# A change to a kernel

A Trainium2 kernel in Tile. Each change is traced through the code before it is run; then its result is given, and at the end why.

## The inputs

From the reference program:

~~~python
D_MODEL = 1024
BATCH = 1
SEQ = 1024
DEPTH = 2
DEC_BATCH = 1
DEC_SEQ = 64
PAST_LEN = 512
CHUNK = 64
N_MIXERS = 2
N_ATTN_LAYERS = (DEPTH + 1) // 2
N_SSM_LAYERS = DEPTH // 2
N_HEADS = 16
N_KV_HEADS = 4
HEAD_DIM = D_MODEL // N_HEADS
Q_PER_KV = N_HEADS // N_KV_HEADS
QKV_DIM = (N_HEADS + 2 * N_KV_HEADS) * HEAD_DIM
ROT_DIM = HEAD_DIM // 4
ROPE_THETA = 500000.0
WINDOW = 128
BAND_CHUNKS = WINDOW // CHUNK
GROUP_SIZE = 16
N_GROUPS = D_MODEL // GROUP_SIZE
STATE_DIM = 64
D_FF = 2816
CONV_WIDTH = 3
NORM_EPS = 1e-6
NEG_INF = -1e30
kernel_name = 'swa_sink_s5_convffn_stream_step'
_drawn_inputs = setup_inputs
def setup_inputs(seed: int = 0) -> dict:
    key = jax.random.key(seed)
    ks = iter(jax.random.split(key, 40))
    f32 = jnp.float32
    def nrm(shape, scale=1.0):
        return jax.random.normal(next(ks), shape, f32) * scale
    na, ns = N_ATTN_LAYERS, N_SSM_LAYERS
    win_rows = min(WINDOW, PAST_LEN)
    lam_im = jnp.pi * jnp.arange(STATE_DIM, dtype=f32)[None, None, :] + nrm((ns, N_GROUPS, STATE_DIM), 0.01)
    return {
        'x_prompt': nrm((BATCH, SEQ, D_MODEL)),
        'x_sample': nrm((DEC_BATCH, DEC_SEQ, D_MODEL)),
        'cache_k': nrm((na, DEC_BATCH, win_rows, N_KV_HEADS, HEAD_DIM)),
        'cache_v': nrm((na, DEC_BATCH, win_rows, N_KV_HEADS, HEAD_DIM)),
        'state_ssm_re': nrm((ns, DEC_BATCH, N_GROUPS, STATE_DIM), 0.5),
        'state_ssm_im': nrm((ns, DEC_BATCH, N_GROUPS, STATE_DIM), 0.5),
        'cache_conv': nrm((DEPTH, DEC_BATCH, CONV_WIDTH - 1, 2 * D_FF)),
        'g_pre_mix': 1.0 + nrm((DEPTH, D_MODEL), 0.05),
        'g_post_mix': 1.0 + nrm((DEPTH, D_MODEL), 0.05),
        'g_pre_ffn': 1.0 + nrm((DEPTH, D_MODEL), 0.05),
        'g_post_ffn': 1.0 + nrm((DEPTH, D_MODEL), 0.05),
        'w_qkv': nrm((na, D_MODEL, QKV_DIM), D_MODEL ** -0.5),
        'b_qkv': nrm((na, QKV_DIM), 0.02),
        'attn_sinks': nrm((na, N_HEADS), 0.5),
        'w_o': nrm((na, D_MODEL, D_MODEL), D_MODEL ** -0.5),
        'b_o': nrm((na, D_MODEL), 0.02),
        'ssm_lam_re': -0.5 + nrm((ns, N_GROUPS, STATE_DIM), 0.01),
        'ssm_lam_im': lam_im,
        'ssm_log_dt': jax.random.uniform(next(ks), (ns, N_GROUPS), f32, math.log(1e-3), math.log(1e-1)),
        'ssm_b_re': nrm((ns, N_GROUPS, STATE_DIM, GROUP_SIZE), (2 * GROUP_SIZE) ** -0.5),
        'ssm_b_im': nrm((ns, N_GROUPS, STATE_DIM, GROUP_SIZE), (2 * GROUP_SIZE) ** -0.5),
        'ssm_c_re': nrm((ns, N_GROUPS, GROUP_SIZE, STATE_DIM), (2 * STATE_DIM) ** -0.5),
        'ssm_c_im': nrm((ns, N_GROUPS, GROUP_SIZE, STATE_DIM), (2 * STATE_DIM) ** -0.5),
        'ssm_d': nrm((ns, D_MODEL)),
        'w_glu': nrm((ns, D_MODEL, 2 * D_MODEL), D_MODEL ** -0.5),
        'b_glu': nrm((ns, 2 * D_MODEL), 0.02),
        'w_up': nrm((DEPTH, D_MODEL, 2 * D_FF), D_MODEL ** -0.5),
        'conv_w': nrm((DEPTH, CONV_WIDTH, 2 * D_FF), CONV_WIDTH ** -0.5),
        'conv_b': nrm((DEPTH, 2 * D_FF), 0.02),
        'w_down': nrm((DEPTH, D_FF, D_MODEL), D_FF ** -0.5),
    }
def setup_inputs(seed=0):
    import zlib
    import numpy as np
    out = dict(_drawn_inputs(seed))
    spreads = {}
    factors = {'attn_sinks': 8.0, 'ssm_lam_re': 15.91, 'b_glu': 3.101}
    for name, (base, spread) in spreads.items():
        noise = np.random.default_rng([zlib.crc32(name.encode()), seed]).standard_normal(out[name].shape)
        drawn = base * np.exp(spread * noise) if base else spread * noise
        out[name] = jnp.asarray(drawn.astype(out[name].dtype))
    for name, factor in factors.items():
        out[name] = (out[name] * factor).astype(out[name].dtype)
    return out
~~~

## The kernel

This version passes the check below. Parts that the changes do not touch are left out, as marked.

~~~python
import math
from contextlib import ExitStack, contextmanager
import concourse.bass as bass
import concourse.tile as tile
from concourse import mybir
from concourse._compat import with_exitstack
F32 = mybir.dt.float32
F32R = mybir.dt.float32r
I32 = mybir.dt.int32
AF = mybir.ActivationFunctionType
ALU = mybir.AluOpType
AX = mybir.AxisListType
P = 128
D = 1024
KD = 8
SEQ, DEC, PAST = 1024, 64, 512
T = SEQ + DEC
BLK = [(0, 384), (384, 384), (768, 320)]
DFF = 2816
KF = DFF // P
MAGIC = 0x5F3759DF
AHEAD = 2
LOW = 1500
NC_ = 137
OKT, OBC, OCC, OSN, PRM = 138, 266, 394, 522, 660
HALVES = ((slice(0, 64), slice(64, 128)), (slice(64, 128), slice(0, 64)))
class Core:
    def __init__(self, ctx, tc, a):
        self.ctx, self.tc, self.nc, self.a = ctx, tc, tc.nc, a
        nc = self.nc
        pool = lambda n, **k: ctx.enter_context(tc.tile_pool(name=n, bufs=1, **k))
        self.ready, self.wsrc = [], [("w_qk", 8), ("w_qk", 0), ("w_qk", 1), ("w_v", 0), ("w_v", 1)] + [("w_qk", m) for m in (2, 3, 9, 4, 5, 6, 7)]
        self.wsrc += [("w_o", m) for m in range(KD)]
        for i in range(2):
            for c in range(KF // 2 + 1):
                up = [("w_up", i, m + e) for m in (2 * c, 2 * c + 1) for e in (0, KF)] if c < KF // 2 else []
                down = [("w_down", i, 2 * c - 2 + e) for e in range(2)] if c > 0 else []
                k = 2 if c < KF // 2 - 1 else 4
                self.wsrc += up[:k] + down + up[k:] + [None] * (k == 4 and c < KF // 2)
            if i == 0:
                self.wsrc.append(None)
                self.wsrc += [("w_glu", m + e) for m in range(KD) for e in (0, KD)]
        self.const = pool("const")
        self.wts = pool("wts")
# ... lines 45 to 48 left out
        self.ps = pool("ps", space=bass.MemoryType.PSUM)
        self.dram = pool("dr", space=bass.MemoryType.DRAM)
        jp = self.col_minus_row()
        self.ident = self.const.tile([P, P], F32, name="ident")
        nc.vector.tensor_scalar(self.ident, jp, 0.0, None, op0=ALU.is_equal)
        self.ones = self.const.tile([P, 1], F32, name="ones")
        nc.vector.memset(self.ones, 1.0 / D)
        self.eps = self.const.tile([P, 1], F32, name="eps")
        nc.vector.memset(self.eps, 1e-6)
        pp = a["pp"]
        self.pp = self.const.tile([P, pp.shape[1]], F32, name="ppt")
        nc.sync.dma_start(self.pp, pp)
        self.nsnk = self.const.tile([P, 8], F32, name="nsnk")
        nc.vector.tensor_scalar(self.nsnk, self.pp[:, PPO["snk"]:PPO["snk"] + 8], -1.0, None, op0=ALU.mult)
    def col_minus_row(self):
        jp = self.t4([P, P], "jp", I32)
        self.nc.gpsimd.iota(jp, pattern=[[1, P]], base=0, channel_multiplier=-1)
        return jp
    def bt(self, pool, b, name, dt=F32):
        n = BLK[b][1]
        if b < 2:
            return pool.tile([P, KD, n], dt, name=name, tag=pool.name + "A", bufs=4 if pool is self.blk else 2)
        return pool.tile([P, KD, n], dt, name=name, tag=pool.name + "B", bufs=2 if pool is self.blk else 1)
    def t4(self, shape, name, dt=F32):
        return self.tmp.tile(shape, dt, name=name, tag="t4", bufs=5)
    def big(self, shape, name, dt=F32R):
        return self.wts.tile(shape, dt, name=name, tag="big", bufs=6)
    def order(self, x, first):
        dep = mybir.DependencyInfo(mybir.DependencyClass.NoSync, mybir.DependencyReason.DATA)
        self.tc.add_manual_dep(x.ins, first.ins.name, dep, reason="order")
    @contextmanager
    def later(self, n):
        p = self.tc.cur_priority
        self.tc.cur_priority = p + n
        yield
        self.tc.cur_priority = p
    @contextmanager
    def boundary(self, nsq=2):
        self.nsq = nsq
        with self.tc.tile_pool(name="bd", bufs=1) as self.bd:
            yield
    def n2(self, n, name):
        return self.bd.tile([P, 2, n], F32, name=name, bufs=self.nsq if name == "sqa" else 2)
    def pt(self, shape, name):
        return self.prep.tile(shape, F32, name=name, tag="pt", bufs=2)
    def mm_ps(self, name="mm"):
        return self.ps.tile([P, 512], F32, name=name, tag="mm", bufs=6)
    def sm_ps(self, name, i):
        return self.ps.tile([P, 512], F32, name=name, tag=f"sm{i}", bufs=1)
    @staticmethod
    def staged(units, beside=()):
        live = []
        beside = iter(beside)
        for u in units + [None] * 8:
            if u is not None:
                live.append(u)
            for v in list(reversed(live)):
                if next(v, StopIteration) is StopIteration:
                    live.remove(v)
            next(beside, None)
        for _ in beside:
            pass
    @staticmethod
    def tail_order(n, k):
        return [(m, b) for m in range(n - k) for b in range(3)] + [(m, b) for b in range(3) for m in range(n - k, n)]
    def unit(self, src):
        self.load_ahead(1 + AHEAD)
        x, w = self.ready.pop(0)
        assert x is src or x == src, "order of use"
        return w
    def load_ahead(self, n):
        while len(self.wsrc) and len(self.ready) < n and self.wsrc[0] is not None:
            x = self.wsrc.pop(0)
            self.ready.append((x, self.load_unit(x)))
    def load_unit(self, src):
        nc = self.nc
        ap = self.a[src[0]]
        for i in src[1:]:
            ap = ap[i]
        raw = self.wts.tile([P, D], F32, name="raw", bufs=2)
        nc.sync.dma_start(raw, ap)
        if src[0] == "w_down" and src[2] >= KF - 2:
            w = self.blk.tile([P, 2, D], F32R, name="whl", tag="blkB", bufs=2)
        else:
            w = self.big([P, 2, D], "whl")
        nc.scalar.activation(w[:, 0], raw, AF.Copy)
        nc.vector.tensor_sub(w[:, 1], raw, w[:, 0].bitcast(F32))
        return w
    def mm3(self, out, w, sl, xh, xl, start, stop):
        nc = self.nc
        nc.tensor.matmul(out, w[:, 0, sl], xl, start=start, stop=False)
        nc.tensor.matmul(out, w[:, 0, sl], xh, start=False, stop=False)
        nc.tensor.matmul(out, w[:, 1, sl], xh, start=False, stop=stop)
    def rstd(self, src, n, tag, root, extra=False, bcast=True, first=False, alt=None, pe=False):
        nc = self.nc
        cuts = [(c, min(c + P, n)) for c in range(0, n, P)] + ([(n - P, n)] if extra else [])
        nt = len(cuts)
        st = [self.mm_ps("st")[:, 0:1] for _ in cuts] if pe else None
        acc = None
        for q in range(4):
            sq = self.n2(n, tag)
            xq = src[:, 2 * q:2 * q + 2]
            if first:
                nc.gpsimd.tensor_mul(sq, xq, xq)
            else:
                nc.scalar.activation(sq, xq, AF.Square)
            if pe:
                self.summed = nc.vector.tensor_add(sq[:, 0], sq[:, 0], sq[:, 1])
                for (c, e), o in zip(cuts, st):
                    nc.tensor.matmul(o[:e - c], sq[:, 0, c:e], self.ones, start=q == 0, stop=q == 3)
            elif q:
                nc.vector.tensor_add(acc, acc, sq)
            else:
                acc = sq
        pr = self.sm_ps("pr", int(tag == "sqb") if alt is None else alt)
        if not pe:
            self.summed = nc.vector.tensor_add(acc[:, 0], acc[:, 0], acc[:, 1])
            st = [pr[:, 384 + i:385 + i] for i in range(nt)]
            for (c, e), o in zip(cuts, st):
                nc.tensor.matmul(o[:e - c], acc[:, 0, c:e], self.ones, start=True, stop=True)
        v = self.small.tile([P, 4, 4], F32, name="nv" + tag, bufs=3)
        x, hx, r, t = (v[:, i, :nt] for i in range(4))
        w = n % P
        if pe:
            parts = [(slice(0, e - c), slice(i, i + 1), st[i][:e - c]) for i, (c, e) in enumerate(cuts)]
        else:
            parts = [(slice(0, u), slice(i, j), pr[:u, 384 + i:384 + j])
                     for u, i, j in ((P, 0, n // P), (w, n // P, n // P + 1), (P, n // P + 1, nt)) if u and j > i and j <= nt]
        if w:
            nc.vector.memset(v, 1.0)
        for p, c, o in parts:
            if root:
                nc.scalar.activation(x[p, c], o, AF.Sqrt, bias=self.eps[p])
                nc.vector.tensor_scalar(hx[p, c], o, 1e-6, -0.5, op0=ALU.add, op1=ALU.mult)
            else:
                nc.vector.tensor_scalar(x[p, c], o, 1e-6, None, op0=ALU.add)
        if root:
            nc.vector.reciprocal(r, x)
            self.refine(r, t, hx)
        else:
            self.inv_root(x, hx, r, t)
        for i, (c, e) in enumerate(cuts[:(n + P - 1) // P] if bcast else []):
            w = e - c
            nc.tensor.transpose(pr[:, c:e], r[:w, i:i + 1].to_broadcast([w, P]), self.ident[:w, :w])
        return pr, r
    def refine(self, r, t, hx):
        nc = self.nc
        nc.vector.tensor_mul(t, r, r)
        nc.vector.tensor_mul(t, t, hx)
        nc.vector.scalar_tensor_tensor(r, t, 1.5, r, op0=ALU.add, op1=ALU.mult)
    def inv_root(self, x, hx, r, t):
        nc = self.nc
        ri = r.bitcast(I32)
        nc.vector.tensor_scalar(ri, x.bitcast(I32), 1, None, op0=ALU.logical_shift_right)
        nc.vector.tensor_scalar(hx, x, -0.5, None, op0=ALU.mult)
        nc.vector.tensor_scalar(ri, ri, -1.0, float(MAGIC), op0=ALU.mult, op1=ALU.add)
        for _ in range(3):
            self.refine(r, t, hx)
    def pre_norm(self, xt, b, g, rb, root=True, extra=None):
        nc = self.nc
        t0, n = BLK[b]
        hh, hl = self.bt(self.blk, b, "hh", F32R), self.bt(self.blk, b, "hl", F32R)
        for k in range(KD):
            gk = g[:, k:k + 1]
            nc.scalar.activation(hh[:, k], xt[:, k], AF.Copy, scale=gk)
            nc.vector.scalar_tensor_tensor(hl[:, k], xt[:, k], gk, hh[:, k].bitcast(F32), op0=ALU.mult, op1=ALU.subtract)
        pr, r = self.rstd(xt, n, "sqb", root, bool(extra), first=extra is not None)
        nc.scalar.activation(rb[:, t0:t0 + n], pr[:, :n], AF.Copy)
        return hh, hl, r
    def post_norm(self, y, b, g, xsrc, root, roomy, out=None):
        nc = self.nc
        n = BLK[b][1]
        if out is not None:
            x = self.blk.tile([P, KD, n], F32, name="xl", tag="blkA", bufs=4)
            xs = [x[:, q:q + 2] for q in range(0, KD, 2)]
        else:
            xs = [self.t4([P, 2, n], "xl") if roomy else self.n2(n, "xl") for _ in range(4)]
        for q in range(4):
            nc.sync.dma_start(xs[q], xsrc[:, 2 * q:2 * q + 2])
        pr, _ = self.rstd(y, n, "sqa", root, alt=b % 2 if out is not None or roomy else None)
        def apply(yields=None):
            for q in range(4):
                for k in range(2 * q, 2 * q + 2):
                    x = nc.vector.scalar_tensor_tensor(y[:, k], y[:, k], g[:, k:k + 1], pr[:, :n], op0=ALU.mult, op1=ALU.mult)
                    if yields is not None and k == 4:
                        self.order(x, yields)
                (nc.vector if q % 2 else nc.gpsimd).tensor_add(y[:, 2 * q:2 * q + 2], y[:, 2 * q:2 * q + 2], xs[q])
                if out is not None:
                    nc.sync.dma_start(out[:, 2 * q:2 * q + 2], y[:, 2 * q:2 * q + 2])
        return apply
    def ffn(self, i, h, rb, after, side=None):
        nc, tc, a = self.nc, self.tc, self.a
# ... lines 241 to 244 left out
        cst = self.small.tile([P, 44, 2, 2], F32, name="cst", bufs=1)
        def up_start(m):
            w = self.unit(("w_up", i, m))
            u = self.t4([P, T + 4], "u")
            nc.vector.memset(u[:, 0:2], 0.0)
            c0 = off["cc"] + (i * 44 + m) * 2
            nc.vector.tensor_copy(u[:, SEQ + 2:SEQ + 4], self.pp[:, c0:c0 + 2])
            return w, u
        def up_block(w, u, b):
            t0, n = BLK[b]
            ps = self.mm_ps()
            for k in range(KD):
                self.mm3(ps[:, :n], w, slice(k * P, (k + 1) * P), h[b][0][:, k], h[b][1][:, k], k == 0, k == KD - 1)
            np_ = min(n, SEQ - t0)
            nc.vector.tensor_mul(u[:, t0 + 2:t0 + 2 + np_], rb[:, t0:t0 + np_], ps[:, :np_])
            if np_ < n:
                nc.vector.tensor_mul(u[:, SEQ + 4:], rb[:, SEQ:], ps[:, np_:n])
        def up_tile(m):
            if m in first:
                w, u = first.pop(m)
            else:
                w, u = up_start(m)
                for b in range(3):
                    up_block(w, u, b)
            nc.vector.tensor_copy(cst[:, m], bass.AP(tensor=u.tensor, offset=u[:, SEQ:SEQ + 2].offset,
                                                     ap=[u.ap[0], [T + 2 - SEQ, 2], [1, 2]]))
            t = self.t4([P, T + 2], "t")
            nc.scalar.activation(t, u[:, 0:T + 2], AF.Identity, bias=cb(m), scale=cw(0, m))
            nc.vector.scalar_tensor_tensor(t, u[:, 1:T + 3], cw(1, m), t, op0=ALU.mult, op1=ALU.add)
            nc.vector.scalar_tensor_tensor(t, u[:, 2:T + 4], cw(2, m), t, op0=ALU.mult, op1=ALU.add)
            return t
        def g_tile(f):
            ta = up_tile(f)
            nc.scalar.activation(ta, ta, AF.Gelu_apprx_tanh)
            tb = up_tile(KF + f)
            nc.vector.tensor_mul(ta[:, :SEQ], ta[:, :SEQ], tb[:, :SEQ])
            nc.vector.tensor_mul(ta[:, SEQ + 2:], ta[:, SEQ + 2:], tb[:, SEQ + 2:])
            gp = self.big([P, 2, T], "g")
            for s, d, n in ((0, 0, SEQ), (SEQ + 2, SEQ, DEC)):
                nc.scalar.activation(gp[:, 0, d:d + n], ta[:, s:s + n], AF.Copy)
                nc.vector.tensor_sub(gp[:, 1, d:d + n], ta[:, s:s + n], gp[:, 0, d:d + n].bitcast(F32))
            return gp
        def down(pairs, last):
            ws = [[self.unit(("w_down", i, 2 * c + k)) for k in range(2)] for c, _ in pairs]
            def part(b, js):
                t0, n = BLK[b]
                start = pairs[0][0] == 0
                if start:
                    y[b] = self.bt(self.yp, b, "y")
                src = [(ws[j][k], pairs[j][1][k]) for j in js for k in range(2)]
                for m in range(KD):
                    ps = self.mm_ps()
                    for w, x in src:
                        self.mm3(ps[:, :n], w, slice(m * P, (m + 1) * P), x[:, 0, t0:t0 + n], x[:, 1, t0:t0 + n],
                                 w is src[0][0], w is src[-1][0])
                    if start:
                        nc.scalar.activation(y[b][:, m], ps[:, :n], AF.Copy)
                    else:
                        nc.vector.tensor_add(y[b][:, m], y[b][:, m], ps[:, :n])
            for b in range(3):
                for js in ([range(len(pairs))] if b else [[j] for j in range(len(pairs))]):
                    part(b, js)
                if last:
                    after(b, y[b])
        first = {m: up_start(m) for m in (0, KF, 1)}
        for b in range(3):
            for w, u in first.values():
                up_block(w, u, b)
        prev = None
        for c in range(KF // 2):
            gs = []
            f_ = 2 * c
            for k in range(2):
                gs.append(g_tile(2 * c + k))
                if prev is not None and k == 0 and c < KF // 2 - 1:
                    down([(c - 1, prev)], False)
                for _ in range(1 if f_ + k < 3 else 2):
                    if side is not None:
                        with self.later(LOW):
                            next(side, None)
            prev, prev2 = gs, prev
        nc.gpsimd.dma_start(a["o_conv"][i], cst.rearrange("p m s j -> p (m s j)"))
        if side is not None:
            for _ in side:
                pass
        self.wsrc.pop(0)
        self.load_ahead(2 + AHEAD)
        with self.boundary(3):
            down([(KF // 2 - 2, prev2), (KF // 2 - 1, prev)], True)
    def attention(self, h, rb, after):
        nc, tc, a = self.nc, self.tc, self.a
        off = PPO
        with tc.tile_pool(name="at", bufs=1) as ap:
            kT = ap.tile([P, 2, T + P], F32, name="kT")
            vt = ap.tile([P, 10, 2 * P], F32, name="vt")
            cs = self.big([P, 2, T], "cs", F32)
            bv = self.t4([P, 2 * P], "bv")
            nc.gpsimd.dma_start(cs, a["rope"])
            nc.gpsimd.dma_start(bv, a["b_v"].to_broadcast([P, 2 * P]))
            nc.gpsimd.dma_start(kT[:, :, T:], a["cache_k"])
            nc.gpsimd.dma_start(vt[:, 9], a["cache_v"])
            swap = [i + 8 if i < 8 else i - 8 if i < 16 else i for i in range(32)]
            q = [None] * 3
            def rope_tile(m, dst, ps_of=self.mm_ps):
                w = self.unit(("w_qk", m))
                for b, (t0, n) in enumerate(BLK):
                    ps = ps_of()
                    for k in range(KD):
                        self.mm3(ps[:, :n], w, slice(k * P, (k + 1) * P), h[b][0][:, k], h[b][1][:, k], k == 0, k == KD - 1)
                    x = self.t4([P, 2, n], "rx")
                    bc = off["bqkv"] + m
                    nc.vector.tensor_mul(x[:, 0], rb[:, t0:t0 + n], ps[:, :n])
                    nc.scalar.activation(x[:, 0], x[:, 0], AF.Identity, bias=self.pp[:, bc:bc + 1])
                    nc.vector.stream_shuffle(x[:, 1], x[:, 0], swap)
                    nc.gpsimd.tensor_mul(x[:, 1], x[:, 1], cs[:, 1, t0:t0 + n])
                    nc.vector.tensor_mul(x[:, 0], x[:, 0], cs[:, 0, t0:t0 + n])
                    nc.vector.tensor_add(dst(b), x[:, 0], x[:, 1])
                    yield
# ... lines 363 to 370 left out
            for tt in range(9):
                b = min(tt // 3, 2)
                o = tt * P - BLK[b][0] if tt < 8 else BLK[2][1] - P
                ps = self.mm_ps()
                for k in range(KD):
                    w, s = wv[k // 4], slice((k % 4) * 256, (k % 4) * 256 + 256)
                    hh, hl = h[b][0][:, k, o:o + P], h[b][1][:, k, o:o + P]
                    nc.tensor.matmul(ps[:, :256], hl, w[:, 0, s], start=k == 0, stop=False)
                    nc.tensor.matmul(ps[:, :256], hh, w[:, 0, s], start=False, stop=False)
                    nc.tensor.matmul(ps[:, :256], hh, w[:, 1, s], start=False, stop=k == KD - 1)
                i = tt - 3 * b if tt < 8 else 3
                nc.vector.scalar_tensor_tensor(vt[:, tt], ps[:, :256], h[b][2][:, i:i + 1], bv, op0=ALU.mult, op1=ALU.add)
# ... lines 383 to 390 left out
            def scores(c, p):
                b = min(c // 6, 2)
                t0 = c * 64 - BLK[b][0]
                odd = c == 16 or c % 2 == 1
                nk = 64 * min(c + 1, 3) if c < 16 else 192
# ... lines 396 to 403 left out
                qb = qbs[c % len(qbs)]
                nc.vector.tensor_copy(qb[:64, :, 0], q[b][:64, p * 4:p * 4 + 4, t0:t0 + 64])
                nc.vector.tensor_copy(qb[64:, :, 1], q[b][64:, p * 4:p * 4 + 4, t0:t0 + 64])
                bg = self.big([P, 2, D], "ptT", F32)
                pt = bg[:, 0].rearrange("q (j e k) -> q j e k", j=4, e=4)
# ... lines 409 to 416 left out
                s4 = self.small.tile([P, 5, 4], F32, name="s4", bufs=3)
                mx, nm, sm, es, rr = (s4[:, i] for i in range(5))
                sps = []
                for jj in range(2):
                    ps = self.mm_ps("sps")[:, :2 * nk].rearrange("q (j k) -> q j k", j=2)
                    for j in range(2):
                        nc.tensor.matmul(ps[:, j], qb[:, 2 * jj + j].rearrange("d a q -> d (a q)"), kT[:, p, k0:k0 + nk],
                                         start=True, stop=True)
                    nc.vector.tensor_reduce(mx[:, 2 * jj:2 * jj + 2], ps, axis=AX.X, op=ALU.max)
                    sps.append(ps)
# ... lines 427 to 439 left out
                for i in range(first, 2):
                    ps = self.mm_ps("tps")
                    for j in range(4):
                        nc.tensor.transpose(ps[:, j * P:(j + 1) * P], pt[:, j, 2 * i:2 * i + 2].rearrange("q e k -> q (e k)"),
                                            self.ident)
                    nc.scalar.activation(tT[:, i], ps, AF.Copy)
                yield
                po = self.sm_ps("po", 0)
                for e in range(2):
                    for i in range(first, 2):
                        nc.tensor.matmul(po[64 * e:64 * e + 64, :256],
                                         vt[:, tiles[i], (2 * p + e) * 64:(2 * p + e) * 64 + 64],
                                         tT[:, i].rearrange("k (j a q) -> k a j q", j=4, a=2)[:, e], start=i == first, stop=i == 1)
                pr = po[:, :256].rearrange("d (j q) -> d j q", j=4)
                if p == 0:
                    nc.vector.tensor_copy(q[b][:, 0:4, t0:t0 + 64], pr)
                else:
                    oo = [x[:, 4:8, t0:t0 + 64] for x in oh[b]]
                    nc.scalar.activation(oo[0], pr, AF.Copy)
                    nc.vector.tensor_sub(oo[1], pr, oo[0].bitcast(F32))
            def rest():
                other = lambda: self.sm_ps("gq", 1)
                yield from k_tile(1, other)
                for m in range(4, 8):
                    yield from q_tile(m, other)
            def half():
                for j in range(2):
                    w = self.unit(("w_o", j))
                    for m in range(2 * j, 2 * j + 2):
                        for b, (t0, n) in enumerate(BLK):
                            ps = self.sm_ps("go", 1)
                            for k in range(4):
                                o = (m % 2) * 512 + k * P
                                self.mm3(ps[:, :n], w, slice(o, o + P), oh[b][0][:, k], oh[b][1][:, k], k == 0, k == 3)
                            nc.scalar.activation(q[b][:, m], ps[:, :n], AF.Identity, bias=bo(m))
                            yield
# ... lines 476 to 479 left out
            def whole(m, b, ps):
                t0, n = BLK[b]
                i = 2 + m // 2 if m < 4 else m
                if i not in ws:
                    ws[i] = self.unit(("w_o", i))
                for k in range(4, KD) if m < 4 else range(KD):
                    o = (m % 2) * 512 + k * P - 512 if m < 4 else k * P
                    self.mm3(ps[:, :n], ws[i], slice(o, o + P), oh[b][0][:, k], oh[b][1][:, k], k == 4 * (m < 4), k == KD - 1)
                if m < 4:
                    nc.vector.tensor_add(q[b][:, m], q[b][:, m], ps[:, :n])
                else:
                    nc.scalar.activation(q[b][:, m], ps[:, :n], AF.Identity, bias=bo(m))
# ... lines 492 to 509 left out
        with self.boundary():
            for m, b in self.tail_order(KD, 4):
                if m >= 4 or b >= 1:
                    whole(m, b, self.mm_ps())
                if m == KD - 1:
                    after(b, q[b])
    def ssm_setup(self):
        nc, a = self.nc, self.a
        NG = 64
        self.prm = self.dram.tile([P, NG, PRM], F32, name="prm")
        self.kd = self.dram.tile([NG * 32, 15, 16], F32, name="kd")
        self.sd = self.dram.tile([P, NG, 2, 16], F32, name="sd")
        self.cf = self.const.tile([P, 5, NG], F32, name="cf")
        self.sg = self.const.tile([P, 2], F32, name="sg")
        nc.vector.memset(self.sg[:64, 0:1], -1.0)
        nc.vector.memset(self.sg[64:, 0:1], 1.0)
        nc.vector.memset(self.sg[:64, 1:2], 1.0)
        nc.vector.memset(self.sg[64:, 1:2], -1.0)
    def ssm_small(self):
        nc, a = self.nc, self.a
        V = nc.vector
        NG = 64
        ta = self.prep.tile([P, 4, 2, 138], F32, name="tab").rearrange("p a b c -> p (a b c)")[:, :12 * NG].rearrange("p (a g) -> p a g", a=12)
        tb = self.prep.tile([P, 4, P], F32, name="t2").rearrange("p a b -> p (a b)")[:, :4 * NG].rearrange("p (a g) -> p a g", a=4)
# ... lines 534 to 538 left out
        MUL, ADD, SUB = ALU.mult, ALU.add, ALU.subtract
        def exp(out, x):
            big = 12582912.0 + 127.0
            ts(T1, x, 1.4426950408889634, MUL, big, ADD)
            ts(T2, T1, big, SUB)
            V.scalar_tensor_tensor(T3, T2, -0.693145751953125, x, op0=MUL, op1=ADD)
            V.scalar_tensor_tensor(T3, T2, -1.42860677e-6, T3, op0=MUL, op1=ADD)
            V.tensor_scalar(T1.bitcast(I32), T1.bitcast(I32), 23, None, op0=ALU.logical_shift_left)
            ts(T2, T3, 1.0 / 40320, MUL)
            for k in range(7, 0, -1):
                V.scalar_tensor_tensor(T2, T2, 1.0 / math.factorial(k), T3, op0=ADD, op1=MUL)
            V.scalar_tensor_tensor(out, T2, 1.0, T1, op0=ADD, op1=MUL)
# ... lines 551 to 574 left out
        pr, pi = pw
# ... lines 576 to 620 left out
    def ssm_chunk(self, q):
        nc, a = self.nc, self.a
        G, V = nc.gpsimd, nc.vector
# ... lines 624 to 630 left out
        bc = self.prep.tile([P, 4, 144], F32, name="bc", bufs=1)
        pw = self.prep.tile([P, 4, 2, 16], F32, name="pw")
# ... lines 633 to 638 left out
        t2 = self.prep.tile([P, 4, P], F32, name="t2")
# ... lines 640 to 658 left out
        for e in range(4):
            r = slice(32 * e, 32 * e + 32)
            nc.tensor.matmul(kps[r, 0:16], bb[:, e], ca[:, e], start=True, stop=True)
            nc.tensor.matmul(kps[r, 16:P], bb[:, e], v4(pp)[:, e].rearrange("p i t -> p t i")[:, 0:7], start=True, stop=True)
        kt = self.prep.tile([P, P + 16], F32, name="kt")
        dm = kt[:, P:]
        for e in range(4):
            r = slice(32 * e, 32 * e + 32)
            nc.vector.tensor_mul(dm[r], bc[r, e, 64:80], self.ident[r, 32 * e:32 * e + 16])
        nc.vector.tensor_copy(kt[:, 16:P], kps[:, 16:P])
        nc.vector.tensor_add(kt[:, 0:16], dm, kps[:, 0:16])
        nc.sync.dma_start(self.kd[g0 * 32:g0 * 32 + P, 7:].rearrange("j t i -> j (t i)"), kt[:, 0:P])
        w = t1[:, 1]
        for s in range(8):
            ws = v4(w)[:, :, :, s]
            pk = lambda i: pw[:, :, i, 7 - s:8 - s].to_broadcast([P, 4, 16])
            V.tensor_mul(ws, bb[:, :, :16], pk(0))
            V.tensor_mul(v4(tmp)[:, :, :, s], b2, pk(1))
        V.tensor_add(w, w, tmp)
        wps = self.sm_ps("wps", 1)
        for e in range(4):
            nc.tensor.transpose(wps[:, e * P:e * P + P], w[:, e], self.ident)
        b3 = self.pt([P, 4, P], "b3")
        nc.scalar.activation(b3, wps.rearrange("p (g n) -> p g n", g=4), AF.Copy)
        nc.sync.dma_start(self.prm[:, gs, OBC:OBC + P], b3)
        tab = self.prep.tile([P, 4, 2, 138], F32, name="tab")
# ... lines 685 to 688 left out
        for m in range(7):
            n = 1 << m
            lo, hi = slice(1, n + 1), slice(n + 1, 2 * n + 1)
            pc, psn = (pw[:, :, i, 9 + m:10 + m].to_broadcast([P, 4, n]) for i in range(2))
            tt = t2[:, :, 0:n]
            G.tensor_mul(c[:, :, hi], c[:, :, lo], pc)
# ... lines 695 to 702 left out
    def ssm_toeplitz(self, q):
        nc = self.nc
        tl, tp = self.pt([P, 8, P], "tl"), self.pt([P, 8, P], "tp")
        kd = self.kd
        for s in range(8):
            src = bass.AP(tensor=kd.tensor, offset=kd[8 * q * 32:8 * q * 32 + 1, 7 - s].offset, ap=[[240, 16], [7680, 8], [1, P]])
            dst = tl.rearrange("(j s) g f -> j s g f", s=8)[:, s]
            nc.sync.dma_start(dst, src)
        nc.scalar.activation(tp.rearrange("p g (i t) -> p g i t", i=16), tl.rearrange("p g (t i) -> p g i t", i=16), AF.Copy)
        nc.sync.dma_start(self.prm[:, 8 * q:8 * q + 8, OKT:OKT + P], tp)
    def ssm_prep(self):
        self.prep_ctx = self.tc.tile_pool(name="prep", bufs=1)
# ... lines 715 to 725 left out
    def ssm_bounce(self, xt, b, g):
        nc = self.nc
        t0, n = BLK[b]
        segs = [(0, n, 48 * b)] if b < 2 else [(0, 256, 96), (256, 320, 129)]
        if b == 0:
            self.hw = {}
            self.hd = self.dram.tile([D, 8, NC_], F32, name="hd")
            self.xs = [self.blk.tile([P, 2, 8, NC_], F32, name="xs", tag="blkA", bufs=4) for _ in range(4)]
# ... lines 734 to 744 left out
    def ssm_norm(self, xt, b):
        nc = self.nc
        n = BLK[b][1]
        ps, r = self.rstd(xt, n, "sqb", True, bcast=False, alt=1 - b % 2, pe=b == 2)
        if b == 0:
            jp = self.col_minus_row()
# ... lines 751 to 761 left out
        for i in range(nt):
            w = min(P, n - i * P)
            nc.vector.tensor_scalar(ex[:w, 16 * i:16 * i + w // 8], self.dsel[:w, :w // 8], r[:w, i:i + 1], None, op0=ALU.mult)
            nc.tensor.matmul(ps[:, 16 * i:16 * i + w // 8], self.lsel[:w], ex[:w, 16 * i:16 * i + w // 8], start=True, stop=True)
        if b < 2:
            nc.scalar.activation(self.rs[:, 48 * b:48 * b + 48], ps[:, :48], AF.Copy)
# ... lines 768 to 770 left out
    def ssm_load(self, q):
        nc = self.nc
        u = self.yp.tile([P, 16, NC_], F32, name="U", tag="ypB" if q == 2 else "ypA", bufs=1 if q == 2 else 2)
        for k in range(2):
            uk = u[:, 8 * k:8 * k + 8]
            self.last_u = nc.sync.dma_start(uk, self.hd[(2 * q + k) * P:(2 * q + k) * P + P].rearrange("(g j) s c -> (j s) g c", j=16))
            nc.vector.tensor_mul(uk, uk, self.rs[:, None, :].to_broadcast([P, 8, NC_]))
        return u
    def ssm_pm(self, q):
        nc = self.nc
        t = self.big([P, 2 * PRM + 276], "pm", F32)
        pm, rd = t[:, :2 * PRM].rearrange("p (g c) -> p g c", g=2), t[:, 2 * PRM:]
        lo, hi = slice(0, 64), slice(64, 128)
        nc.sync.dma_start(pm[lo, :, :OSN], self.prm[lo, 2 * q:2 * q + 2, :OSN])
        nc.sync.dma_start(pm[hi, :, OKT:PRM], self.prm[hi, 2 * q:2 * q + 2, OKT:])
        nc.scalar.activation(pm[hi, :, :OKT], pm[lo, :, :OKT], AF.Copy)
        nc.scalar.activation(pm[lo, :, OSN:PRM], pm[hi, :, OSN:PRM], AF.Copy, scale=-1.0)
        for e in range(2):
            nc.scalar.activation(rd[:, 138 * e:138 * e + 138], self.mask, AF.Copy, scale=self.cf[:, 4, 2 * q + e:2 * q + e + 1])
        return pm, rd
    def ssm(self, after):
        nc, tc, a = self.nc, self.tc, self.a
        off = PPO
        yd = self.dram.tile([D, 8, NC_], F32, name="yd")
        zh, zl = [None] * 3, [None] * 3
        with tc.tile_pool(name="ss", bufs=1) as sp:
            us = [self.ssm_load(0)]
            if True:
                self.order(self.hw[2], self.last_u)
            us.append(self.ssm_load(1))
            self.order(self.spill(), self.last_u)
            us.append(self.ssm_load(2))
            U = lambda g: us[g // 16][:, g % 16]
            h0 = sp.tile([P, 64], F32, name="h0")
            nc.gpsimd.dma_start(h0, a["s_h0"])
            fin = sp.tile([P, 2, 64, 2], F32, name="fin")
            ys = [None]
            self.mask = sp.tile([P, 138], F32, name="mask")
# ... lines 809 to 811 left out
            def batch(q):
# ... lines 813 to 821 left out
                for e in range(2):
                    nc.tensor.matmul(v2(p1)[:, e], pm[:, e, OBC:OBC + P], U(2 * q + e), start=True, stop=True)
                wk = sp.tile([P, 3, 2, 138], F32, name="wk", bufs=5)
                A, t, G = (wk[:, i] for i in range(3))
# ... lines 826 to 837 left out
                for o, g_ in enumerate((gc, gs)):
                    x = g_[:, :, 128:138]
                    nc.scalar.copy(fin[:, o, 2 * q:2 * q + 2], bass.AP(tensor=x.tensor, offset=x.offset, ap=[x.ap[0], [138, 2], [9, 2]]))
                yield
                p3 = self.mm_ps("p3")
                for e in range(2):
                    nc.tensor.matmul(v2(p3)[:, e], pm[:, e, OKT:OKT + P], U(2 * q + e), start=True, stop=False)
                    nc.tensor.matmul(v2(p3)[:, e], pm[:, e, OCC:OCC + P], gc[:, e, 0:NC_], start=False, stop=False)
                    nc.tensor.matmul(v2(p3)[:, e], pm[:, e, OCC:OCC + P], gs[:, e, 0:NC_], start=False, stop=True)
                if q % 4 == 0:
                    ys[0] = self.t4([P, 8, NC_], "ys")
                nc.scalar.activation(ys[0][:, 2 * (q % 4):2 * (q % 4) + 2], v2(p3), AF.Copy)
                if q % 4 == 3:
                    kt = q // 4
                    nc.scalar.dma_start(yd[kt * P:kt * P + P].rearrange("(g i) t c -> (i t) g c", i=16), ys[0])
                    yf = self.t4([P, 8, NC_], "yf")
                    nc.sync.dma_start(yf, yd[kt * P:kt * P + P])
                    z = self.t4([P, T], "z")
                    yv = yf.rearrange("p t c -> p c t")
                    nc.scalar.activation(z[:, 0:SEQ].rearrange("p (c t) -> p c t", t=8), yv[:, 0:128], AF.Gelu_apprx_tanh)
                    nc.scalar.activation(z[:, SEQ:].rearrange("p (c t) -> p c t", t=8), yv[:, 129:137], AF.Gelu_apprx_tanh)
                    for b, (t0, n) in enumerate(BLK):
                        if kt == 0:
                            zh[b], zl[b] = self.bt(self.blk, b, "zh", F32R), self.bt(self.blk, b, "zl", F32R)
                        nc.scalar.activation(zh[b][:, kt], z[:, t0:t0 + n], AF.Copy)
                        nc.vector.tensor_sub(zl[b][:, kt], z[:, t0:t0 + n], zh[b][:, kt].bitcast(F32))
            self.staged([batch(q) for q in range(32)])
            fo = sp.tile([P, P], F32, name="fo")
            nc.vector.tensor_add(fo, fin[:, 0].rearrange("p g s -> p (g s)"), fin[:, 1].rearrange("p g s -> p (g s)"))
            nc.gpsimd.dma_start(a["o_st"], fo)
        y = [None] * 3
        ws = {}
        with self.boundary():
            for m, b in self.tail_order(KD, 2):
                t0, n = BLK[b]
                if m not in ws:
                    ws[m] = self.unit(("w_glu", m)), self.unit(("w_glu", m + KD))
                wa, wb = ws[m]
                if m == 0:
                    y[b] = self.bt(self.yp, b, "y")
                pa, pb = self.mm_ps("pa"), self.mm_ps("pb")
                for ps, w in ((pb, wb), (pa, wa)):
                    for k in range(KD):
                        self.mm3(ps[:, :n], w, slice(k * P, (k + 1) * P), zh[b][:, k], zl[b][:, k], k == 0, k == KD - 1)
                sg = self.t4([P, n], "sg")
                bg = off["bglu"] + m
                nc.scalar.activation(sg, pb[:, :n], AF.Sigmoid, bias=self.pp[:, bg + 8:bg + 9])
                nc.vector.scalar_tensor_tensor(y[b][:, m], pa[:, :n], self.pp[:, bg:bg + 1], sg, op0=ALU.add, op1=ALU.mult)
                if m == KD - 1:
                    after(b, y[b])
PPO = {}
def pp_layout():
    o = 0
    for n, w in (("g", 64), ("snk", 8), ("bqkv", 10), ("bo", 8), ("bglu", 16), ("cw", 2 * 3 * 44), ("cb", 88), ("cc", 176)):
        PPO[n] = o
        o += w
    return o
PPW = pp_layout()
def host_inputs(z):
    import numpy as np
    f = lambda v: np.asarray(v)
    col = lambda v: np.ascontiguousarray(v.reshape(-1, P).T)
    x = np.concatenate([f(z["x_prompt"])[0], f(z["x_sample"])[0]], 0)
    out = {"x": np.ascontiguousarray(x.T.reshape(KD, P, T).transpose(1, 0, 2))}
    g = [col(f(z[n])[i]) for i in range(2) for n in ("g_pre_mix", "g_post_mix", "g_pre_ffn", "g_post_ffn")]
    cc = f(z["cache_conv"])[:, 0]
# ... lines 904 to 909 left out
    out["pp"] = np.concatenate(parts, 1)
    out["w_up"] = np.ascontiguousarray(f(z["w_up"]).reshape(2, KD, P, 44, P).transpose(0, 3, 2, 1, 4)).reshape(2, 44, P, D)
    out["w_down"] = f(z["w_down"]).reshape(2, KF, P, D)
    unit = lambda w: np.ascontiguousarray(w.reshape(KD, P, -1, P).transpose(2, 1, 0, 3)).reshape(-1, P, D)
    wq = f(z["w_qkv"])[0]
    out["w_qk"] = unit(wq[:, qk])
# ... lines 916 to 939 left out
    out["rope"] = rope.reshape(P, 2, T)
    return out
OUTS = {"o_y": (P, KD, T), "o_conv": (2, P, 176), "o_kp": (P, 2, P), "o_ks": (P, 2, P), "o_vp": (P, 256), "o_vs": (P, 256), "o_st": (P, P)}
def build(tc, a):
    nc = tc.nc
    with ExitStack() as ctx:
        c = Core(ctx, tc, a)
        g = lambda j: c.pp[:, PPO["g"] + j * 8:PPO["g"] + j * 8 + 8]
        cols = lambda v: [v[:, :, t0:t0 + n] for t0, n in BLK]
        xin = cols(a["x"])
        xd = [c.dram.tile([P, KD, T], F32, name=f"x{i}") for i in range(3)]
# ... lines 951 to 962 left out
        def then(post, xs, xo, pre):
            nxt = [None] * 3
            rb, ys, todo = [], [], []
            def f(b, y):
                ys.append(y)
                todo.append((b, c.post_norm(y, b, g(post), xs[b], post != 5, post == 3, xo[b] if pre is None else None)))
                if b == 1 and pre in (None, 4):
                    return
                while todo:
                    d, apply = todo.pop(0)
                    apply(c.summed if d == 1 and todo else None)
                    if pre is not None:
                        done(d)
            def done(b):
                if pre == 4:
                    c.ssm_bounce(ys[b], b, g(pre))
                    if b == 2:
                        for d in range(3):
                            c.ssm_norm(ys[d], d)
                        c.spill = lambda: nc.sync.dma_start(xo[2], ys[2])
                        return
                nc.sync.dma_start(xo[b], ys[b])
                if pre != 4 and b:
                    second(b - 1)
                    if b == 2:
                        second(2)
            def second(b):
                if b == 0:
                    rb.append(c.t4([P, T], "rb"))
                nxt[b] = c.pre_norm(ys[b], b, g(pre), rb[0], pre != 6)
            return f, nxt, rb
        f, n1, r1 = then(1, xin, cols(xd[0]), 2)
        c.attention(h, rb, f)
# ... lines 996 to 1001 left out
def kernel(**inputs):
# ... lines 1003 to 1005 left out
    arr = host_inputs(inputs)
    nc = _bacc.Bacc("TRN2", target_bir_lowering=False, num_devices=1)
    a = {k: nc.dram_tensor("in_" + k, v.shape, F32, kind="ExternalInput").ap() for k, v in arr.items()}
    for k, s in OUTS.items():
        a[k] = nc.dram_tensor("out_" + k, s, F32, kind="ExternalOutput").ap()
    with tile.TileContext(nc, schedule_with_timeline_sim=True) as tc:
        build(tc, a)
    r = _run(nc, [{"in_" + k: v for k, v in arr.items()}], core_ids=[0]).results[0]
# ... lines 1014 to 1017 left out
    cv = r["out_o_conv"].reshape(2, P, 44, 2, 2).transpose(3, 0, 4, 2, 1).reshape(2, 2, 1, 2, 5632)
    return (y[None, :SEQ], y[None, SEQ:], kk("out_o_kp"), vv("out_o_vp"), kk("out_o_ks"), vv("out_o_vs"),
            st(0, 0), st(1, 0), st(0, 1), st(1, 1), cv[0], cv[1])
~~~

## The check

Each version is built for the chip and then run in the instruction-level simulator with its race detector on. The run must end, and the outputs must be finite and agree with the reference within bounds. A version can fail by a data race, a semaphore race, a deadlock, NaN or inf, wrong values, a read of memory that it has not written, or a refusal by the build. The simulator fills memory that was never written with NaN and refuses most reads of bytes that still belong to an earlier tile. Tile gives a tile its slot at its first write; tiles of one tag take their slots in the order in which the code first writes them, while other ready work may be reordered; a deadlock over slots is found when the kernel is built.

## Change 1, to the kernel above

~~~diff
--- before.py
+++ after.py
@@ -868,7 +868,7 @@
         y = [None] * 3
         ws = {}
         with self.boundary():
-            for m, b in self.tail_order(KD, 2):
+            for m, b in self.tail_order(KD, 4):
                 t0, n = BLK[b]
                 if m not in ws:
                     ws[m] = self.unit(("w_glu", m)), self.unit(("w_glu", m + KD))
~~~

### Trace

1. The diff has one hunk. In `ssm`, the final loop's order goes from `tail_order(KD, 2)` to `tail_order(KD, 4)`. It touches the order of (m, b), the lifetime of the `w_glu` units in tag `big` (6 slots), PSUM tag `mm` (6 slots), and tag `t4` through `sg`. Shapes, indices and engines stay the same.

2. The two orders. `tail_order(n, k)` gives `[(m, b) for m in range(n - k) for b in range(3)]`, then b outside and m inside over the last k. With k=2, m=0..5 each run b=0,1,2, then (6,0),(7,0),(6,1),(7,1),(6,2),(7,2). With k=4, m=0..3 each run three blocks, then (4,0),(5,0),(6,0),(7,0),(4,1),(5,1),(6,1),(7,1),(4,2),(5,2),(6,2),(7,2). Both cover 24 pairs once.

3. Does each y tile still see all its writes before it is consumed? `y[b]` is created at m == 0, which comes first for every b, and `after(b, y[b])` runs at m == 7. With k=4, (7,0) follows (4,0),(5,0),(6,0). Coverage is complete, and `after` is called for b=0,1,2 in order, as before.

4. Does the weight order still match `wsrc`? The list is `("w_glu", m + e) for m in range(KD) for e in (0, KD)`. A unit is taken at the first encounter of m, which remains 0,1,...,7, and each time takes m then m+8. The assertion in `unit` holds.

5. Which tag holds those units? `load_unit` sends only `w_down` units with index >= KF-2 to `blkB`; every `w_glu` unit goes through `self.big([P, 2, D], "whl")`, with `bufs=6`. Its first write is `nc.scalar.activation(w[:, 0], raw, AF.Copy)`. One m therefore occupies two slots.

6. How many must be alive together? For m=0..3 the three blocks run back to back: unit pair m is last read at (m,2), and its slots come free before much else is needed. In the tail, pair 4 is last read at (4,2), pair 5 at (5,2), pair 6 at (6,2), pair 7 at (7,2). By (7,0) the code needs 4,12,5,13,6,14,7,15 all loaded: eight tiles against six slots. For comparison, k=2 needs pairs 6 and 7, four tiles, plus the two loaded by `AHEAD`: six, an exact fit.

7. Run the loads. At (6,0), `unit(("w_glu", 6))` and `unit(("w_glu", 14))` top up `ready` to three before each pop, so 7 and 15 are issued there. Tiles of one tag are first written in code order, so 4,12,5,13,6,14 have taken their slots before 7. These six fill the tag once all earlier tiles are released. Unit 7's first write then needs one of the six freed, and the earliest final reader of any of them is a matmul of (4,2).

8. Could the scheduler run (4,1) and (4,2) ahead of (7,0), as their weights are ready? Their outputs are `pa, pb = self.mm_ps("pa"), self.mm_ps("pb")` in tag `mm`, whose tiles are first written in code order. The pb tile of (7,0) is first written by a matmul reading `wb` = unit 15, and its pa by one reading unit 7. The pb of (4,1) comes later in that tag, so it cannot take its slot before those are written. `sg` in `t4` is ordered similarly.

9. The cycle: unit 7's first write waits for a release of a pair-4, 5 or 6 tile; that release waits for (4,2) or a later b=2 step; those wait for the `mm` tiles of (7,0) to be first written; those wait for units 15 and 7. No schedule escapes, since both tag orders are fixed.

10. Does attention's use of `tail_order(KD, 4)` contradict this? There `whole` takes a single unit for each m >= 4, so the tail holds four tiles, and two ahead make six. The `w_glu` loop takes pairs, so the same k doubles the load.

11. Other places: `mm` tiles are released after each step's activation and `scalar_tensor_tensor`; bank use and accumulation flags are unaltered. Left-out lines of `ssm` do not change `big`'s six slots or the reads of pair 4 at b=2.

12. Weighing: the only fault is the slot cycle on `big`, certain on every schedule and met while the kernel is being built, ahead of any data comparison. The forecast is a deadlock over slots.

Verdict before the run: it deadlocks (chance of passing: 3 in 100).

### Result

The version deadlocked.

~~~text
DeadlockException: Deadlock detected!
Tile xl_14931 (needed by I-14935, InstDMACopy from kernel.py::227) is waiting for a slot of tag 'xl' (without tag= or offset=, a tile's tag is its name) of pool 'bd' (bufs=2); all of that tag's slots are held by xl_14929, xl_14930.
Tile raw_14866 (needed by I-14867, InstDMACopy from kernel.py::129) is waiting for a slot of tag 'raw' (without tag= or offset=, a tile's tag is its name) of pool 'wts' (bufs=2); all of that tag's slots are held by raw_14803, raw_14808.
Tile whl_14805 (needed by I-14806, InstActivation from kernel.py::134) is waiting for a slot of tag 'big' of pool 'wts' (bufs=6); all of that tag's slots are held by whl_14510, whl_14515, whl_14679, whl_14684, whl_14742, whl_14747.
If the tiles on a line above must be live at the same time, raise bufs= for their tag or give some of them another tag.
  line 1011, in kernel: with tile.TileContext(nc, schedule_with_timeline_sim=True) as tc:
~~~

## Trying a fix

Steps 6 to 9 found this: `whl_14805` is unit 7, and the six holders of `big`, `whl_14510` to `whl_14747`, are pairs 4, 5 and 6. The `xl` and `raw` lines follow from it. The tail may keep at most three pairs, which fill six slots.

~~~diff
--- before.py
+++ after.py
@@ -869,5 +869,5 @@
         ws = {}
         with self.boundary():
-            for m, b in self.tail_order(KD, 4):
+            for m, b in self.tail_order(KD, 3):
                 t0, n = BLK[b]
                 if m not in ws:
~~~

The tail stays one pair longer than in the kernel that passed. Units 5, 13, 6, 14, 7 and 15 fill the six `big` slots, so (7,0) can run. The two `w_up` units loaded ahead are first written after unit 15 and wait only for (5,2), which needs neither of them; they hold both `raw` slots meanwhile, and no other load is due before `ffn`. No space is added, and sums keep their order. The remaining risk is scheduling around the waiting loads. Chance of passing: 92 in 100.

The patched version passed the check.

The run confirms that a tail of three pairs fits the six `big` slots and that the two `w_up` units loaded ahead can wait; it was not a run on a chip. The patch cures the fault and adds no ordering edge. It gives up one of the two pairs that the change moved into the tail: m=4 again finishes its three blocks before m=5. No other printed place needs mending.

## Why change 1 failed

A tile keeps its slot until its last use, and first writes within one tag follow code order, as the check's description states. Every weight tile that the tail's three blocks reread must therefore fit in its tag's `bufs` at once. Before the change, k=2 reread two pairs, so four of the six slots in `big` were required.

On a chip. The build stops while the instructions are being ordered, so no program exists and nothing reaches a chip.

The trace in hindsight. Steps 6 to 9 decided it: eight tiles against six slots, with the `mm` order blocking (4,2).

Step 6 is false where it calls k=2 "six, an exact fit". The tail requires four tiles. The two units ahead are `w_up`, which may wait, and the patched version passes with six required and two more ahead. The k=4 count of eight left such units out, so the two counts were unlike. The "two ahead make six" of step 10 likewise counts tiles that may be held, not tiles that are required: attention's tail requires four.

Step 11 mentions left-out lines of `ssm`, but the verdict does not rest on them.

To carry over. When a loop over blocks is moved outside a loop over weight units, count the weight tiles that every block rereads against the tag's `bufs`, counting each unit per step. Leave out of that required count only prefetched tiles that no step of the loop needs and whose first writes come after those of all the needed tiles; one written earlier in the code takes a slot first.
